# A change to a kernel

A Trainium2 kernel in raw Bass. Each change is traced through the code before it is run; then its result is given, and at the end why.

## The inputs

From the reference program:

~~~python
D_MODEL = 1024
BATCH = 1
SEQ = 256
DEPTH = 2
N_A_LAYERS = DEPTH // 2
N_B_LAYERS = DEPTH - N_A_LAYERS
EPS = 1e-6
HG_EXPAND = 128
HG_HEADS = D_MODEL // HG_EXPAND
HG_DK = D_MODEL // HG_HEADS
HG_DV = D_MODEL // HG_HEADS
HG_CHUNK = 64
DIL_GROUPS = ((128, 1), (512, 4), (2048, 16))
N_GROUPS = len(DIL_GROUPS)
HEAD_DIM = 128
KV_PER_GROUP = 2
Q_PER_KV = 2
Q_WIDTH = N_GROUPS * KV_PER_GROUP * Q_PER_KV * HEAD_DIM
KV_WIDTH = N_GROUPS * KV_PER_GROUP * HEAD_DIM
ATT_OUT_WIDTH = KV_PER_GROUP * Q_PER_KV * HEAD_DIM
ROT_DIM = HEAD_DIM // 4
ROPE_THETA = 500000.0
Q_BLOCK = 128
PEER_HEADS = 8
PEER_TOPK = 16
N_KEYS = 128
N_EXPERTS = N_KEYS * N_KEYS
PEER_DKEY = 256
PEER_CHUNK = 128
kernel_name = "yoco_hgrn2_dilated_attn_peer"
_drawn_inputs = setup_inputs
def setup_inputs(seed: int = 0) -> dict:
    key = jax.random.key(seed)
    ks = jax.random.split(key, 20)
    nrm = jax.random.normal
    D = D_MODEL
    return {
        "x": nrm(ks[0], (BATCH, SEQ, D), jnp.float32),
        "hgrn_norm": 1.0 + 0.02 * nrm(ks[1], (N_A_LAYERS, D), jnp.float32),
        "hgrn_w_in": nrm(ks[2], (N_A_LAYERS, D, 4 * D), jnp.float32) * D ** -0.5,
        "hgrn_lb_logits": 0.1 * nrm(ks[3], (N_A_LAYERS + 1, D), jnp.float32),
        "hgrn_out_norm": 1.0 + 0.02 * nrm(ks[4], (N_A_LAYERS, HG_DV), jnp.float32),
        "hgrn_w_out": nrm(ks[5], (N_A_LAYERS, D, D), jnp.float32) * D ** -0.5,
        "kv_norm": 1.0 + 0.02 * nrm(ks[6], (D,), jnp.float32),
        "w_kv": nrm(ks[7], (D, 2 * KV_WIDTH), jnp.float32) * D ** -0.5,
        "k_norm": 1.0 + 0.02 * nrm(ks[8], (HEAD_DIM,), jnp.float32),
        "attn_norm": 1.0 + 0.02 * nrm(ks[9], (N_B_LAYERS, D), jnp.float32),
        "w_q": nrm(ks[10], (N_B_LAYERS, D, Q_WIDTH), jnp.float32) * D ** -0.5,
        "q_norm": 1.0 + 0.02 * nrm(ks[11], (N_B_LAYERS, HEAD_DIM), jnp.float32),
        "w_o": nrm(ks[12], (N_B_LAYERS, ATT_OUT_WIDTH, D), jnp.float32) * ATT_OUT_WIDTH ** -0.5,
        "ffn_norm": 1.0 + 0.02 * nrm(ks[13], (DEPTH, D), jnp.float32),
        "peer_w_q": nrm(ks[14], (DEPTH, D, PEER_HEADS * PEER_DKEY), jnp.float32) * D ** -0.5,
        "peer_sub_keys": nrm(ks[15], (DEPTH, 2, N_KEYS, PEER_DKEY // 2), jnp.float32) * (PEER_DKEY // 2) ** -0.5,
        "peer_u": nrm(ks[16], (DEPTH, N_EXPERTS, D), jnp.float32) * D ** -0.5,
        "peer_v": nrm(ks[17], (DEPTH, N_EXPERTS, D), jnp.float32) * PEER_HEADS ** -0.5,
    }
def setup_inputs(seed=0):
    import zlib
    import numpy as np
    out = dict(_drawn_inputs(seed))
    spreads = {}
    factors = {'kv_norm': 5.058, 'k_norm': 6.104, 'attn_norm': 7.297, 'q_norm': 6.089}
    for name, (base, spread) in spreads.items():
        noise = np.random.default_rng([zlib.crc32(name.encode()), seed]).standard_normal(out[name].shape)
        drawn = base * np.exp(spread * noise) if base else spread * noise
        out[name] = __import__('jax').numpy.asarray(drawn.astype(out[name].dtype))
    for name, factor in factors.items():
        out[name] = (out[name] * factor).astype(out[name].dtype)
    return out
~~~

## The kernel

This version passes the check below. Parts that the changes do not touch are left out, as marked.

~~~python
import concourse.bass as bass
from concourse import mybir
from contextlib import ExitStack
F32 = mybir.dt.float32
U32 = mybir.dt.uint32
U8 = mybir.dt.uint8
ALU = mybir.AluOpType
ACT = mybir.ActivationFunctionType
AX = mybir.AxisListType
P = 128
D = 1024
KT_D = D // P
TILES = 2
EPS = 1e-6
HG_HEADS = D // P
# ... lines 16 to 24 left out
TOPK = 16
PART = 2
PARTS = ((0, 1), (1, 1), (2, 2), (4, 2), (6, 2))
N_KEYS = 128
N_EXPERTS = N_KEYS * N_KEYS
PHASES = 4
RING = 8
# ... lines 32 to 47 stand in the diff
LAYER_ROWS = ((*range(W_IN, W_KV), *range(W_P0, W_P1)), (*range(W_KV, W_P0), *range(W_P1, W_END)))
LENT, AHEAD = 7, 3
LENT_FIRST = W_KV
# ... lines 51 to 53 left out
    for layer, t in ((0, 0), (0, 1), (1, 0), (1, 1)):
# ... lines 55 to 68 left out
CHUNKS, HOMES, RINGED, KEPT = place_chunks()
GAIN_ROWS = 5
ROW_HG, ROW_KV, ROW_ATT, ROW_F0, ROW_F1 = range(GAIN_ROWS)
GAIN_HG = GAIN_KV = 0
GAIN_F0 = GAIN_F1 = 1
# ... lines 74 to 80 left out
class Chain:
    def __init__(self, engine, sem):
        self.engine, self.sem, self.n, self.base, self.step = engine, sem, 0, 0, None
    def tick(self, ins):
        self.n += 1
        ins.then_inc(self.sem, 1)
    def link(self, ins):
        self.tick(ins)
        self.engine.wait_ge(self.sem, self.base + self.n if self.step is None else self.step + (self.base + self.n))
# ... lines 90 to 94 left out
def later_half(a, level):
    return a.rearrange("p (b s w) -> p b s w", s=2, w=P >> level)[:, :, 1, :]
class Count:
# ... lines 98 to 103 stand in the diff
        self.met = {}
# ... lines 105 to 107 left out
def build(nc, x_d, wall_d, gains_d, lb_d, headg_d, rope_d, amask_d, lmask_d, ident_d, iota_d, skt_d,
          u_d, v_d, out_d):
    ctx = ExitStack()
    with ctx:
        def sb(name, shape, dt=F32):
            return ctx.enter_context(nc.sbuf_tensor(name, shape, dt))
        def sem(name):
            return ctx.enter_context(nc.semaphore(name))
        u_ring = sb("u_ring", [P, RING, D])
        v_ring = sb("v_ring", [P, RING, D])
        lent = [ring[:, 2 * n:2 * n + 2, :].rearrange("p r d -> p (r d)") for ring in (u_ring, v_ring)
                for n in range(RING // 2)][0:LENT]
# ... lines 120 to 126 stand in the diff
        headg = sb("headg", [P, 3, HD])
        lbl = sb("lbl", [P, 2, HG_HEADS])
        lb_a = sb("lb_a", [P, HG_HEADS])
# ... lines 130 to 136 stand in the diff
        idx_all = sb("idx_all", [P, PHASES * SLOTS], U32)
        gate_all = sb("gate_all", [P, PHASES * SLOTS])
# ... lines 139 to 141 left out
        qT, kT, bT, eT, qe, ke, gi, raw, on, sT, vi, state = (part(n * D, D) for n in range(12))
# ... lines 143 to 160 left out
        xr = sb("xr", [P, TILES])
# ... lines 162 to 168 left out
        ci = sb("ci", [P, PART, TOPK], U32)
        ab = sb("ab", [P, PART, 2, TOPK], U32)
# ... lines 171 to 184 stand in the diff
        bank = [pb("bank0", 512), pb("bank1", 512)]
        tr = pb("tr", D)
        scp = pb("scp", D)
# ... lines 188 to 192 left out
        w_in = [sem(f"w_in{r}") for r in range(WRING)]
# ... lines 194 to 199 left out
        bank_read = sem("bank_read")
        u_in = [sem(f"u_in{r}") for r in range(RING)]
        v_in = [sem(f"v_in{r}") for r in range(RING)]
        u_used = sem("u_used")
        v_used = sem("v_used")
        idx_ready = sem("idx_ready")
        zi_ready = sem("zi_ready")
        ez_ready = sem("ez_ready")
# ... lines 208 to 214 stand in the diff
        act_side = sem("act_side")
# ... lines 216 to 223 left out
        pair_read = sem("pair_read")
# ... lines 225 to 227 left out
        pv_done = sem("pv_done")
# ... lines 229 to 246 stand in the diff
                yield from route(phase)
            parts = {}
# ... lines 249 to 265 left out
        def _(sp):
# ... lines 267 to 273 stand in the diff
                src = wall_d[CHUNKS[n]]
                kind, at = HOMES[n]
                if kind == "ring":
                    if at >= WRING:
                        sp.wait_ge(w_used, WRING + RINGED[at - WRING] + 1)
                    sp.dma_start(w_ring[:, at % WRING, :], src).then_inc(w_in[at % WRING], 16)
                elif kind == "lent":
                    sp.dma_start(lent[at], src).then_inc(lent_in[2 * at // RING], 16)
                elif kind == "ahead":
                    sp.dma_start(ahead[at], src).then_inc(ahead_in, 16)
                elif n in KEPT[0::2]:
                    if n > KEPT[0]:
                        sp.wait_ge(w_used, WRING + KEPT[1] + 1)
                    sp.dma_start(kept[:, :], src).then_inc(kept_in, 16)
# ... lines 288 to 291 left out
            for dst, src in ((on, lmask_d), (headg[:, :, :], headg_d), gain(GAIN_F0, ROW_F0), (skt[:, :, :, :], skt_d),
                             (iota[:, :], iota_d), (h[:, 1, :], x_d[1]), gain(GAIN_ATT, ROW_ATT)):
                sp.dma_start(dst, src).then_inc(later_in, 16)
# ... lines 295 to 298 left out
            at = LENT_FIRST + RING
# ... lines 300 to 302 left out
            sp.wait_ge(mixed, TILES)
            for dst, src in ((amask, amask_d), gain(GAIN_KV, ROW_KV), (rope[:, :, :, :], rope_d)):
                sp.dma_start(dst, src).then_inc(late_in, 16)
            for t in range(TILES):
                stream(at, W_P0 - W_KV)
                at += W_P0 - W_KV
                if t == 0:
                    sp.wait_ge(acc_read, 1)
                    dst, src = gain(GAIN_F1, ROW_F1)
                    sp.dma_start(dst, src).then_inc(gain_in, 16)
# ... lines 313 to 315 left out
            sp.wait_ge(acc_read, PHASES - 1)
            sp.dma_start(out_d[0], h[:, 0, :]).then_inc(stored, 16)
            for c in range(2):
                s = slice(c * 512, (c + 1) * 512)
                sp.wait_ge(acc_read, PHASES + c)
# ... lines 321 to 323 left out
        def _(pool):
            nc.gpsimd.memset(qe, 0.0).then_inc(cleared, 1)
            nc.gpsimd.memset(sT, 0.0).then_inc(cleared, 1)
            pool.sem_inc(u_used, RING)
            pool.sem_inc(v_used, 1 + RING)
            def fetch(ring, table, arrived, n, r):
                slot = n * RING + r
                chunk = r // 2 + (RING // 2 if ring is v_ring else 0)
                if n == 0 and chunk < LENT:
# ... lines 333 to 342 stand in the diff
            for n in range(PHASES * ROUNDS):
                if n % GROUPS == 0:
                    pool.wait_ge(idx_ready, n // GROUPS + 1)
# ... lines 346 to 350 left out
        def _(dve):
# ... lines 352 to 354 left out
            link, tick = chain.link, chain.tick
            count = Count()
            def tt(out, a, b, op):
                return V.tensor_tensor(out, a, b, op)
            def wait_next(sem, n=1):
                dve.wait_ge(sem, count.next(sem.name, n))
# ... lines 361 to 394 left out
            def pair_is_read():
                dve.sem_inc(pair_read, 1)
# ... lines 397 to 410 left out
            def hgrn(t):
                token_rsqrt(t)
                if t == 0:
                    dve.wait_ge(consts_in, 16 * EARLY)
# ... lines 415 to 422 stand in the diff
                wait_next(projected)
# ... lines 424 to 453 left out
                for level in range(LEVELS + 1):
                    if level < LEVELS:
# ... lines 456 to 458 left out
                        link(decay(level + 1, 0, k_dst, kT))
                        dve.sem_inc(operands, 1)
# ... lines 461 to 466 stand in the diff
                    count.pairs += 1
                    if level:
# ... lines 469 to 482 left out
                def gates(c):
                    s = slice(c * 512, (c + 1) * 512)
# ... lines 485 to 490 stand in the diff
                    b3 = heads_of(bT)
                    link(tt(heads_of(eT), b3[:, :, P - 1:P].to_broadcast([P, HG_HEADS, P]), b3, ALU.subtract))
# ... lines 493 to 515 left out
                count.pairs += 1
                if t == 0:
# ... lines 518 to 524 stand in the diff
                cos, sin = (rope[:, t, m:m + 1, :].to_broadcast([P, n, HALF_ROT]) for m in range(2))
                tick(tt(rp[:, 0, 0:n, :], x1, cos, ALU.mult))
# ... lines 527 to 536 left out
            def attention(t):
                if t == 0:
                    dve.wait_ge(late_in, 16 * LATE)
                dve.wait_ge(acc_read, t + 1)
# ... lines 541 to 566 stand in the diff
                        link(V.reciprocal(rt[:, j:j + 1], den[:, j - 1:j]))
# ... lines 568 to 579 left out
                dve.sem_inc(bank_read, 1)
# ... lines 581 to 587 stand in the diff
                        (link if op is ops[-1] and m is of[-1] else tick)(op(m))
            def key_part(p):
                lo, heads = PARTS[p]
                if p < 3:
                    wait_next(projected)
                pairs = [(n, a) for n in range(heads) for a in range(2)]
                sc = lambda m: s_all[:, lo + m[0], m[1], :]
                first = lambda a, m: a[:, m[0], m[1], 0:8]
                last = lambda a, m: a[:, m[0], m[1], 8:16]
# ... lines 597 to 605 left out
            def pair_part(phase, p):
                layer, t = PHASE_OF[phase]
                lo, heads = PARTS[p]
                dve.wait_ge(transposed, count.normed)
                hot_n = hot[:, 0:2 * heads * TOPK, :]
                each([lambda n: V.max(cs[:, n, 0:8], cand[:, n, :])], range(heads))
# ... lines 612 to 619 stand in the diff
                tick(V.tensor_scalar(ab[:, 0:heads, 0, :], ci[:, 0:heads, :], 4, None, ALU.logical_shift_right))
                link(V.tensor_scalar(ab[:, 0:heads, 1, :], ci[:, 0:heads, :], TOPK - 1, None, ALU.bitwise_and))
                link(V.tensor_copy(abf[:, 0:heads, :, :], ab[:, 0:heads, :, :]))
                link(tt(hot_n, over(abf[:, 0:heads, :, :].rearrange("p n a k -> p (n a k)"), TOPK),
                        iota[:, :].unsqueeze(1).to_broadcast([P, 2 * heads * TOPK, TOPK]), ALU.is_equal))
                h4 = hot_n.rearrange("p (m k) n -> p m k n", k=TOPK)
# ... lines 626 to 646 stand in the diff
                    dve.wait_ge(gain_in, 16)
                for first, width, of, _ in PIECES[layer]:
                    s = slice(first, first + width)
                    count.chunks += of
                    dve.wait_ge(w_used, WRING + count.chunks)
                    hc = h[:, t, s]
# ... lines 653 to 659 stand in the diff
                dve.sem_inc(mixed, 1)
                token_rsqrt(t)
                link(V.tensor_copy(xr[:, t:t + 1], rs[:, 0:1]))
# ... lines 663 to 689 stand in the diff
                return (attention if layer else hgrn)(t)
            def gather(phase, lo, hi):
                layer, t = PHASE_OF[phase]
                first = phase * ROUNDS + lo
                def round_of(i, n):
# ... lines 695 to 704 stand in the diff
                    gate = (first + n) * RING
                    gate = gate_all[:, gate:gate + RING] if i is None else gate_all[:, bass.ds(i * (GROUPS * RING) + gate, RING)]
# ... lines 707 to 709 left out
                    rows.link(tt(zi[:, c], zi[:, c], z[:, c], ALU.mult))
                    dve.sem_inc(zi_ready, 1)
# ... lines 712 to 725 stand in the diff
                        for n in range(GROUPS):
                            round_of(i, n)
                    rows.leave((hi - lo) // GROUPS)
                else:
# ... lines 730 to 749 stand in the diff
            dve.wait_ge(x_in, 16)
            run(gather, mixer, route)
        @block.scalar
        def _(act):
            A = nc.scalar
            chain = Chain(act, act_side)
            link, tick = chain.link, chain.tick
            count = Count()
            def wait_next(sem, n=1):
                act.wait_ge(sem, count.next(sem.name, n))
# ... lines 760 to 772 left out
            def take_bank(chunks, *moves):
                count.chunks += chunks
                act.wait_ge(w_used, WRING + count.chunks)
                source = bank[count.banks % 2]
# ... lines 777 to 779 left out
                act.sem_inc(bank_read, 1)
# ... lines 781 to 835 left out
            def attention(t):
# ... lines 837 to 846 left out
                tokens = slice(t * P, (t + 1) * P)
# ... lines 848 to 866 left out
                count.banks += 1
                take_transposes((xT[:, 0:4, :].rearrange("p n t -> p (n t)"), tr[:, 0:512]))
# ... lines 869 to 882 stand in the diff
                def queries(c):
                    take_bank(2, (qpT[layer][:, 4 * c:4 * c + 4, :].rearrange("p n t -> p (n t)"), 0, 512, ACT.Copy, 1.0))
                def scores(c):
# ... lines 886 to 889 left out
                    act.sem_inc(bank_read, 1)
                    count.banks += 1
                def head(n):
# ... lines 893 to 897 left out
                    act.sem_inc(bank_read, 1)
                    count.banks += 1
                    act.sem_inc(projected, 1)
                for first, width, _, at in PIECES[layer]:
                    take_transposes((xT[:, first // P:(first + width) // P, :].rearrange("p n t -> p (n t)"),
                                     tr[:, at:at + width]))
# ... lines 904 to 916 stand in the diff
                yield rest(phase)
            def mixer(phase):
                layer, t = PHASE_OF[phase]
                return (attention if layer else hgrn)(t)
            def gather(phase, lo, hi):
                first = phase * ROUNDS + lo
                def round_of(i, n):
# ... lines 924 to 929 stand in the diff
                        tick(A.activation(h[:, earlier, 0:512], acc[:, 0:512], ACT.Copy))
                        link(A.activation(h[:, earlier, 512:D], acc[:, 512:D], ACT.Copy))
                        act.sem_inc(acc_read, 1)
# ... lines 933 to 941 stand in the diff
                        for n in range(GROUPS):
# ... lines 943 to 950 left out
        def _(pe):
            M = nc.tensor.matmul
            count = Count()
            def wait_next(sem, n=1):
                pe.wait_ge(sem, count.next(sem.name, n))
            def transpose(blocks):
                if count.transposes:
                    pe.wait_ge(transposes_read, count.transposes)
# ... lines 959 to 965 stand in the diff
                wait_next(to_transpose)
                transpose(blocks)
            def transpose_part(blocks, n, at):
                wait_next(to_transpose)
                pe.wait_ge(transposes_read, count.transposes - min(n, 1))
# ... lines 971 to 986 stand in the diff
                kind, at = HOMES[n]
                if kind == "ring":
                    pe.wait_ge(w_in[at % WRING], 16 * (at // WRING + 1))
                    return w_ring[:, at % WRING, :]
                if kind == "lent":
                    pe.wait_ge(lent_in[2 * at // RING], 16 * LENT_OF[2 * at // RING])
# ... lines 993 to 996 left out
                pe.wait_ge(kept_in, 16 * (at + 1))
# ... lines 998 to 1003 left out
            def lent_read(chunks):
                pe.wait_ge(w_used, WRING + LENT_FIRST + chunks)
# ... lines 1006 to 1024 left out
            def hgrn(t):
                def scores(level):
                    wait_next(operands)
                    if count.pairs >= 2:
                        pe.wait_ge(pair_read, count.pairs - 1)
# ... lines 1030 to 1059 left out
                pe.wait_ge(pair_read, count.pairs)
# ... lines 1061 to 1070 left out
                if t == 0:
                    wait_next(to_transpose)
# ... lines 1073 to 1079 stand in the diff
                for c in range(2):
                    transpose_part(width(on)[4 * c:4 * c + 4], c, c * 512)
# ... lines 1082 to 1098 left out
            def attention(t):
# ... lines 1100 to 1115 left out
                def score(j):
                    pe.wait_ge(pair_read, count.pairs)
# ... lines 1118 to 1145 left out
                yield
# ... lines 1147 to 1163 stand in the diff
                    turn_of[c] = count.banks
                def scores(c):
                    out = take_turn()
                    pe.wait_ge(bank_read, turn_of[c])
# ... lines 1168 to 1171 left out
                def head(n):
# ... lines 1173 to 1186 left out
                    pe.wait_ge(bank_read, turn)
# ... lines 1188 to 1190 left out
                head(0)
# ... lines 1192 to 1204 stand in the diff
                return (attention if layer else hgrn)(t)
            level_buffers = ((qe, ke), (xn[:, :], raw))
            def gather(phase, lo, hi):
# ... lines 1208 to 1231 stand in the diff
                            round_of(i, n)
                else:
# ... lines 1234 to 1248 stand in the diff
    import numpy as np
# ... lines 1250 to 1260 left out
    gains = np.stack([get["hgrn_norm"][0], get["kv_norm"], get["attn_norm"][0], get["ffn_norm"][0], get["ffn_norm"][1]])
    headg = np.ascontiguousarray(np.broadcast_to(
        np.stack([get["hgrn_out_norm"][0], get["k_norm"], get["q_norm"][0]])[None], (P, 3, HD)))
    lbl = get["hgrn_lb_logits"].reshape(2, HG_HEADS, P).transpose(2, 0, 1)
    skt = get["peer_sub_keys"].transpose(3, 0, 1, 2)
    tokens = TILES * P
# ... lines 1267 to 1278 left out
    for level in range(1, LEVELS + 1):
        w = P >> level
        level_masks.append((i // (2 * w) == j // (2 * w)) & ((i // w) % 2 == 1) & ((j // w) % 2 == 0))
    lmask = np.stack(level_masks, 1).astype(np.float32).reshape(P, -1)
    iota = np.ascontiguousarray(np.broadcast_to(np.arange(TOPK, dtype=np.float32), (P, TOPK)))
    nc = bacc.Bacc("TRN2", target_bir_lowering=False, num_devices=1)
    arrays, args = {}, []
    for name, a in dict(
            x=get["x"].reshape(TILES, P, D), wall=wall, gains=gains, lb=lbl, headg=headg, rope=rope, amask=amask,
            lmask=lmask, ident=np.eye(P, dtype=np.float32), iota=iota, skt=skt,
            u=get["peer_u"].reshape(-1, D), v=get["peer_v"].reshape(-1, D)).items():
        a = np.ascontiguousarray(a)
        arrays[f"in_{name}"] = a
        args.append(nc.dram_tensor(f"in_{name}", a.shape, mb.dt.from_np(a.dtype), kind="ExternalInput").ap())
    args.append(nc.dram_tensor("out_0", (TILES, P, D), mb.dt.float32, kind="ExternalOutput").ap())
# ... lines 1294 to 1296 left out
~~~

## The check

Each version is built for the chip and then run in the instruction-level simulator with its race detector on. The run must end, and the outputs must be finite and agree with the reference within bounds. A version can fail by a data race, a semaphore race, a deadlock, NaN or inf, wrong values, a read of memory that it has not written, or a refusal by the build. The simulator fills memory that was never written with NaN and refuses most reads of bytes that still belong to an earlier tile.

## Change 1, to the kernel above

~~~diff
--- before.py
+++ after.py
@@ -32,16 +32,15 @@
 GROUPS = TOPK // RING
 ROUNDS = HEADS * GROUPS
 SLOTS = HEADS * TOPK
-WRING = 4
+WRING = 3
 CHUNK = 2048
-LAST_ROWS = 5
-VECTOR_ROUNDS, VECTOR_ROWS = (*range(12, 16), *range(28, 32), *range(44, 48)), 2
+PACK = 4
+TOK = P // PACK
 GELU_CUBE = 0.044715
 GELU_SCALE = 0.7978845608028654
 LOWEST = -3.0e38
 EARLY, LATER, LATE = 3, 7, 3
 ROW_LINKS = 4
-PSUM_ROUNDS = 6
 PIECES = (((0, 512, 2, 0), (512, 256, 1, 512), (768, 256, 1, 0)), ((0, 512, 1, 0), (512, 512, 1, 512)))
 RSQRT_SEED = float(0x5F3759DF)
 W_IN, W_OUT, W_KV, W_Q, W_O, W_P0, W_P1, W_END = 0, 16, 20, 26, 32, 34, 42, 50
@@ -98,6 +97,8 @@
     def __init__(self):
         self.chunks = 0
         self.banks = 0
+        self.parts = 0
+        self.alone = -1
         self.transposes = 0
         self.normed = 0
         self.pairs = 0
@@ -120,7 +121,8 @@
         kept = sb("kept", [P, CHUNK])
         w_ring = sb("w_ring", [P, WRING, CHUNK])
         h = sb("h", [P, TILES, D])
-        xp = sb("xp", [P, TILES, D])
+        xp = sb("xp", [P, D])
+        xrep = sb("xrep", [P, PACK, D])
         xn = sb("xn", [P, D])
         xT = sb("xT", [P, KT_D, P])
         gains = sb("gains", [P, 3, D])
@@ -130,7 +132,8 @@
         lb_b = sb("lb_b", [P, HG_HEADS])
         rope = sb("rope", [P, TILES, 2, HALF_ROT])
         lmask = sb("lmask", [P, LEVELS + 1, P], U8)
-        ident = sb("ident", [P, P])
+        ident = sb("ident", [P, P])[:, :]
+        stack = sb("stack", [P, TOK])[:, :]
         iota = sb("iota", [P, TOPK])
         ones = sb("ones", [P, P])
         skt = sb("skt", [P, 2, 2, N_KEYS])
@@ -171,14 +174,14 @@
         abf = sb("abf", [P, PART, 2, TOPK])
         hot = xn[:, :].rearrange("p (m n) -> p m n", n=TOPK)
         ef = sb("ef", [P, PART, 2, TOPK])
-        en = sb("en", [P, PART, TOPK])
+        flat = sb("flat", [P, 2, PART * TOPK])
         gsum = sb("gsum", [P, PART])
         z = sb("z", [P, TOPK])
         zi = sb("zi", [P, TOPK])
         ez = sb("ez", [P, TOPK])
         gz = sb("gz", [P, TOPK])
         act_w = sb("act_w", [P, TOPK])
-        diag = sb("diag", [P, RING, P])
+        diag = sb("diag", [P, RING, TOK])
         def pb(name, width):
             return ctx.enter_context(nc.psum_tensor(name, [P, width], F32))
         acc = pb("acc", D)
@@ -208,7 +211,6 @@
         act_ready = sem("act_ready")
         diag_ready = sem("diag_ready")
         acc_done = sem("acc_done")
-        row_added = sem("row_added")
         acc_read = sem("acc_read")
         dve_rows = sem("dve_rows")
         dve_side = sem("dve_side")
@@ -229,18 +231,18 @@
         scored = sem("scored")
         cleared = sem("cleared")
         factor_ready = sem("factor_ready")
+        stack_ready = sem("stack_ready")
+        slots_ready = sem("slots_ready")
+        slots_turned = sem("slots_turned")
+        xn_ready = sem("xn_ready")
+        rep_full = sem("rep_full")
+        rep_read = sem("rep_read")
         mixed = sem("mixed")
         stored = sem("stored")
         PHASE_OF = [(0, 0), (0, 1), (1, 0), (1, 1)]
         block = ctx.enter_context(nc.Block())
-        def by_vector(n):
-            return VECTOR_ROWS * sum(m < n for m in VECTOR_ROUNDS)
-        def first_for_pe(n):
-            return VECTOR_ROWS if n in VECTOR_ROUNDS else 0
-        def worked_by_pe(n, r):
-            return n * RING + r + 1 - by_vector(n) - first_for_pe(n)
-        def rows_for_pe(phase, n):
-            return RING - LAST_ROWS if phase == PHASES - 1 and n == ROUNDS - 1 else RING
+        def by_token(a, c):
+            return a[c * TOK:(c + 1) * TOK]
         def run(rows_of, mixer, route):
             def side(phase):
                 yield from mixer(phase)
@@ -267,7 +269,7 @@
             def gain(n, row):
                 return gains[:, n, :], gains_d[row:row + 1, :].to_broadcast([P, D])
             sp.dma_start(h[:, 0, :], x_d[0]).then_inc(x_in, 16)
-            for dst, src in (gain(GAIN_HG, ROW_HG), (ident[:, :], ident_d), (lbl[:, :, :], lb_d)):
+            for dst, src in (gain(GAIN_HG, ROW_HG), (ident, ident_d), (lbl[:, :, :], lb_d)):
                 sp.dma_start(dst, src).then_inc(consts_in, 16)
             sp.sem_inc(w_used, WRING)
             def load(n):
@@ -333,10 +335,8 @@
                     pool.wait_ge(lent_free, chunk + 1)
                 if ring is u_ring:
                     pool.wait_ge(u_used, slot + 1)
-                elif n - 1 in VECTOR_ROUNDS and r < VECTOR_ROWS:
-                    pool.wait_ge(row_added, by_vector(n - 1) + r + 1)
                 else:
-                    pool.wait_ge(v_used, slot + 2 - by_vector(n))
+                    pool.wait_ge(v_used, slot + 2)
                 nc.gpsimd.indirect_dma_start(
                     out=ring[:, r, :], out_offset=None, in_=table,
                     in_offset=bass.IndirectOffsetOnAxis(ap=idx_all[:, slot:slot + 1], axis=0)).then_inc(arrived[r], 16)
@@ -415,8 +415,13 @@
                 scale_gain(t, GAIN_HG, xn[:, :], rs[:, 0:1])
                 if t == 0:
                     lower_bound()
-                yield
-                yield
+                    link(V.tensor_reduce(stack, ident.rearrange("p (c m) -> p m c", c=PACK), AX.X, ALU.add))
+                    dve.sem_inc(stack_ready, 1)
+                count.banks += 1
+                yield
+                count.banks += 2
+                yield
+                count.banks += 2
                 if t == 0:
                     dve.wait_ge(later_in, 16 * LATER)
                     link(V.tensor_copy(lmask[:, :, :].rearrange("p l t -> p (l t)"), on))
@@ -461,6 +466,7 @@
                         if level + 2 <= LEVELS:
                             exponents(level + 2)
                     if level % 2 == 0:
+                        count.banks += 1 if level < 4 else 0
                         yield
                     from_pe()
                     pair = (scp, tr)[count.pairs % 2]
@@ -485,6 +491,7 @@
                     gate_by(gi[:, s], on[:, s])
                     g3 = heads_of(gi[:, s], HG_HEADS // 2)
                     link(tt(g3, g3, headg[:, 0:1, :].to_broadcast([P, HG_HEADS // 2, HD]), ALU.mult))
+                count.banks += 1
                 wait_next(projected, 2)
                 gates(0)
                 if t == 0:
@@ -518,7 +525,6 @@
                     dve.sem_inc(arena_free, 1)
                 yield
                 count.chunks += 16
-                count.banks += 8
             def rotate(x, n, t):
                 x3 = heads_of(x, n)
                 x1, x2 = x3[:, :, 0:HALF_ROT], x3[:, :, HALF_ROT:2 * HALF_ROT]
@@ -541,26 +547,31 @@
                 token_rsqrt(t)
                 link(V.tensor_copy(hr[:, :], rs[:, 0:1]))
                 scale_gain(t, GAIN_KV, xn[:, :], hr[:, :])
-                yield
+                count.banks += 1
+                yield
+                count.banks += 2
                 yield
                 dve.wait_ge(transposed, count.transposes)
                 scale_gain(t, GAIN_ATT, xn[:, :], hr[:, :])
+                count.banks += 1
                 yield
                 wait_next(projected)
                 norm_heads(ks, NKH, 1)
                 rotate(ks, NKH, t)
                 dve.sem_inc(to_transpose, 1)
                 count.transposes += 1
+                count.banks += 2
                 yield
                 wait_next(projected)
                 norm_heads(qs, NQH, 2)
                 rotate(qs, NQH, t)
                 dve.sem_inc(to_transpose, 1)
                 count.transposes += 2
+                count.banks += 1
                 yield
                 nk = P * (t + 1)
                 mask = amask[:, 0:3 * P] if t == 0 else amask[:, 3 * P:9 * P]
-                o = bank[(count.banks + 6) % 2]
+                o = bank[(count.banks - 1) % 2]
                 for j in range(NJH + 1):
                     if j > 0:
                         wait_next(pv_done)
@@ -581,7 +592,6 @@
                 dve.sem_inc(to_transpose, 1)
                 yield
                 count.chunks += 12
-                count.banks += 7
             def each(ops, of):
                 for op in ops:
                     for m in of:
@@ -612,8 +622,8 @@
                 each([lambda n: V.max_index(ci[:, n, 0:8], cs[:, n, 0:8], cand[:, n, :]),
                       lambda n: V.match_replace(cand[:, n, :], cs[:, n, 0:8], cand[:, n, :], LOWEST)], range(heads))
                 each([lambda n: V.max(cs[:, n, 8:16], cand[:, n, :])], range(heads))
-                g3 = gate_all[:, phase * SLOTS + lo * TOPK:phase * SLOTS + (lo + heads) * TOPK]\
-                    .rearrange("p (n k) -> p n k", n=heads)
+                m = heads * TOPK
+                g3 = flat[:, 1, 0:m].rearrange("p (n k) -> p n k", n=heads)
                 tick(tt(g3, cs[:, 0:heads, :], cs[:, 0:heads, 0:1].to_broadcast([P, heads, TOPK]), ALU.subtract))
                 each([lambda n: V.max_index(ci[:, n, 8:16], cs[:, n, 8:16], cand[:, n, :])], range(heads))
                 ask()
@@ -626,21 +636,24 @@
                 link(tt(h4, h4, tif[:, 0:heads, :, :].rearrange("p n a k -> p (n a) k").unsqueeze(2)
                         .to_broadcast([P, 2 * heads, TOPK, TOPK]), ALU.mult))
                 link(V.tensor_reduce(ef[:, 0:heads, :, :].rearrange("p n a k -> p (n a k)"), hot_n, AX.X, ALU.add))
-                link(V.scalar_tensor_tensor(out=en[:, 0:heads, :], in0=ef[:, 0:heads, 0, :], scalar=float(N_KEYS),
-                                            in1=ef[:, 0:heads, 1, :],
+                link(V.scalar_tensor_tensor(out=flat[:, 0, 0:m].rearrange("p (n k) -> p n k", n=heads), in0=ef[:, 0:heads, 0, :],
+                                            scalar=float(N_KEYS), in1=ef[:, 0:heads, 1, :],
                                             op0=ALU.mult, op1=ALU.add))
-                V.tensor_scalar(idx_all[:, phase * SLOTS + lo * TOPK:phase * SLOTS + (lo + heads) * TOPK],
-                                en[:, 0:heads, :].rearrange("p n k -> p (n k)"), float(layer * N_EXPERTS), None, ALU.add)\
-                    .then_inc(idx_ready, heads)
-            def gate_part(phase, p):
-                lo, heads = PARTS[p]
-                g3 = gate_all[:, phase * SLOTS + lo * TOPK:phase * SLOTS + (lo + heads) * TOPK]\
-                    .rearrange("p (n k) -> p n k", n=heads)
+                tick(V.tensor_scalar(flat[:, 0, 0:m], flat[:, 0, 0:m], float(layer * N_EXPERTS), None, ALU.add))
                 answer()
                 link(V.tensor_reduce(gsum[:, 0:heads], g3, AX.X, ALU.add))
                 link(V.reciprocal(gsum[:, 0:heads], gsum[:, 0:heads]))
                 link(V.scalar_tensor_tensor(out=g3, in0=g3, scalar=0.5, in1=over(gsum[:, 0:heads], TOPK), op0=ALU.mult,
                                             op1=ALU.mult))
+                dve.sem_inc(slots_ready, 1)
+                count.parts += 1
+                turned = bank[count.banks % 2]
+                count.banks += 1
+                dve.wait_ge(slots_turned, count.parts)
+                first = phase * SLOTS + lo * TOPK
+                V.tensor_copy(idx_all[:, first:first + m], turned[:, 0:m]).then_inc(idx_ready, heads)
+                link(V.tensor_copy(gate_all[:, first:first + m], turned[:, m:2 * m]))
+                dve.sem_inc(bank_read, 1)
             def route(phase):
                 layer, t = PHASE_OF[phase]
                 if phase == TILES:
@@ -653,7 +666,7 @@
                     link(tt(hc, hc, bank[count.banks % 2][:, 0:width], ALU.add))
                     dve.sem_inc(bank_read, 1)
                     count.banks += 1
-                    link(tt(xp[:, t, s], hc, gains[:, (GAIN_F0, GAIN_F1)[layer], s], ALU.mult))
+                    link(tt(xp[:, s], hc, gains[:, (GAIN_F0, GAIN_F1)[layer], s], ALU.mult))
                     count.transposes += 1
                     dve.sem_inc(to_transpose, 1)
                 count.normed = count.transposes
@@ -663,27 +676,23 @@
                 dve.sem_inc(factor_ready, 1)
                 yield
                 dve.wait_ge(transposed, count.normed)
-                for c in range(2):
-                    s = slice(c * 512, (c + 1) * 512)
-                    (link if c else tick)(V.tensor_scalar(scp[:, s], xp[:, t, s], xr[:, t:t + 1], None, ALU.mult))
-                if phase + 1 < PHASES:
-                    link(V.tensor_scalar(xp[:, t, :], xp[:, t, :], xr[:, t:t + 1], None, ALU.mult))
+                link(V.tensor_scalar(xp[:, :], xp[:, :], xr[:, t:t + 1], None, ALU.mult))
+                dve.sem_inc(xn_ready, 1)
                 count.chunks += 8
-                count.banks += 10
+                count.banks += 5
                 key_part(0)
                 pair_part(phase, 0)
-                yield
-                gate_part(phase, 0)
+                count.banks += 3
+                yield
                 key_part(1)
                 pair_part(phase, 1)
+                count.banks += 2
                 yield rest(phase)
             def rest(phase):
-                gate_part(phase, 1)
                 for p in range(2, len(PARTS)):
                     key_part(p)
                     yield
                     pair_part(phase, p)
-                    gate_part(phase, p)
                     yield
             def mixer(phase):
                 layer, t = PHASE_OF[phase]
@@ -695,10 +704,11 @@
                     at = lambda per, value: value if i is None else i * (GROUPS * per) + value
                     g = (lo + n) % GROUPS
                     c = slice(g * RING, (g + 1) * RING)
-                    tokens = scp[:, :] if phase + 1 == PHASES or lo + n < PSUM_ROUNDS else xp[:, t, :]
                     for r in range(RING):
+                        if lo + n == 0 and r < PACK:
+                            dve.wait_ge(rep_read, PACK * phase + r + 1)
                         dve.wait_ge(u_in[r], at(16, 16 * (first + n + 1)))
-                        V.scalar_tensor_tensor(out=u_ring[:, r, :], in0=u_ring[:, r, :], scalar=1.0, in1=tokens,
+                        V.scalar_tensor_tensor(out=u_ring[:, r, :], in0=u_ring[:, r, :], scalar=1.0, in1=xrep[:, r % PACK, :],
                                                op0=ALU.mult, op1=ALU.mult,
                                                accum_out=z[:, g * RING + r:g * RING + r + 1]).then_inc(u_used, 1)
                     dve.wait_ge(u_used, at(RING, RING + (first + n + 1) * RING))
@@ -712,14 +722,6 @@
                     dve.wait_ge(ez_ready, at(1, first + n + 1))
                     V.scalar_tensor_tensor(out=act_w[:, c], in0=ez[:, c], scalar=1.0, in1=gz[:, c], op0=ALU.add,
                                            op1=ALU.mult).then_inc(act_ready, 1)
-                    for r in range(first_for_pe(first + n)):
-                        at_row = by_vector(first + n) + r
-                        dve.wait_ge(act_ready, first + n + 1)
-                        dve.wait_ge(v_in[r], 16 * (first + n + 1))
-                        if at_row:
-                            dve.wait_ge(row_added, at_row)
-                        V.scalar_tensor_tensor(out=h[:, t, :], in0=v_ring[:, r, :], scalar=act_w[:, g * RING + r:g * RING + r + 1],
-                                               in1=h[:, t, :], op0=ALU.mult, op1=ALU.add).then_inc(row_added, 1)
                 if hi - lo > GROUPS:
                     with dve.Fori(0, (hi - lo) // GROUPS) as i:
                         rows.enter(i, ROW_LINKS * GROUPS)
@@ -730,20 +732,10 @@
                     for n in range(hi - lo):
                         round_of(None, n)
                 if hi == ROUNDS and phase + 1 == PHASES:
-                    r0 = RING - LAST_ROWS
-                    last = v_ring[:, r0, :]
-                    weight = lambda r: act_w[:, TOPK - RING + r:TOPK - RING + r + 1]
-                    dve.wait_ge(act_ready, PHASES * ROUNDS)
-                    dve.wait_ge(v_in[r0], 16 * PHASES * ROUNDS)
-                    link(V.tensor_scalar(last, last, weight(r0), None, ALU.mult))
-                    for r in range(r0 + 1, RING):
-                        dve.wait_ge(v_in[r], 16 * PHASES * ROUNDS)
-                        link(V.scalar_tensor_tensor(out=last, in0=v_ring[:, r, :], scalar=weight(r), in1=last,
-                                                    op0=ALU.mult, op1=ALU.add))
                     dve.wait_ge(acc_done, phase + 1)
                     for c in range(2):
                         s = slice(c * 512, (c + 1) * 512)
-                        link(tt(h[:, t, s], acc[:, s], last[:, s], ALU.add))
+                        link(V.tensor_copy(h[:, t, s], acc[:, s]))
                         dve.sem_inc(acc_read, 1)
             level_buffers = ((qe, ke), (xn[:, :], raw))
             link(V.memset(ones[:, :], 1.0))
@@ -869,14 +861,14 @@
                 count.chunks += 2
                 count.banks += 2
                 yield
-            def route_part(phase, p):
-                lo, heads = PARTS[p]
-                g = gate_all[:, phase * SLOTS + lo * TOPK:phase * SLOTS + (lo + heads) * TOPK]
+            def route_part(p):
+                g = flat[:, 1, 0:PARTS[p][1] * TOPK]
                 give(g, g, ACT.Exp)
             def rest(phase):
                 for p in range(2, len(PARTS)):
                     yield
-                    route_part(phase, p)
+                    route_part(p)
+                    count.banks += 1
                     yield
             def route(phase):
                 layer, t = PHASE_OF[phase]
@@ -904,13 +896,15 @@
                 head(0)
                 head(1)
                 yield
-                route_part(phase, 0)
+                route_part(0)
                 queries(1)
+                count.banks += 1
                 queries(2)
                 scores(1)
                 scores(2)
                 yield
-                route_part(phase, 1)
+                route_part(1)
+                count.banks += 1
                 queries(3)
                 scores(3)
                 act.sem_inc(projected, 1)
@@ -924,6 +918,14 @@
                     at = lambda per, value: value if i is None else i * (GROUPS * per) + value
                     g = (lo + n) % GROUPS
                     c = slice(g * RING, (g + 1) * RING)
+                    if lo + n == 0:
+                        if phase == 0:
+                            act.wait_ge(stack_ready, 1)
+                        act.wait_ge(u_used, RING + SLOTS * phase)
+                        for m in range(PACK):
+                            act.wait_ge(rep_full, PACK * phase + m + 1)
+                            source = (scp, tr)[m % 2]
+                            A.activation(xrep[:, m, :], source[:, :], ACT.Copy).then_inc(rep_read, 1)
                     if phase and lo + n == 0:
                         earlier = PHASE_OF[phase - 1][1]
                         act.wait_ge(acc_done, phase)
@@ -933,9 +935,9 @@
                     act.wait_ge(zi_ready, at(1, first + n + 1))
                     A.activation(ez[:, c], zi[:, c], ACT.Tanh, scale=GELU_SCALE).then_inc(ez_ready, 1)
                     act.wait_ge(act_ready, at(1, first + n + 1))
-                    for r in range(first_for_pe(first + n), rows_for_pe(phase, lo + n)):
-                        act.wait_ge(v_used, at(RING, (first + n) * RING + r + 2 - by_vector(first + n)))
-                        A.activation(diag[:, r, :], ident[:, :], ACT.Copy,
+                    for r in range(RING):
+                        act.wait_ge(v_used, at(RING, (first + n) * RING + r + 2))
+                        A.activation(diag[:, r, :], stack, ACT.Copy,
                                      scale=act_w[:, g * RING + r:g * RING + r + 1]).then_inc(diag_ready, 1)
                 if hi - lo > GROUPS:
                     with act.Fori(0, (hi - lo) // GROUPS) as i:
@@ -959,7 +961,7 @@
                 if count.pairs:
                     pe.wait_ge(pair_read, count.pairs)
                 for n, src in enumerate(blocks):
-                    ins = nc.tensor.transpose(tr[:, n * P:(n + 1) * P], src, ident[:, :])
+                    ins = nc.tensor.transpose(tr[:, n * P:(n + 1) * P], src, ident)
                 ins.then_inc(transposed, 1)
                 count.transposes += 1
             def transpose_new(blocks):
@@ -971,16 +973,36 @@
                 if n == 0:
                     pe.wait_ge(pair_read, count.pairs)
                 for m, src in enumerate(blocks):
-                    ins = nc.tensor.transpose(tr[:, at + m * P:at + (m + 1) * P], src, ident[:, :])
+                    ins = nc.tensor.transpose(tr[:, at + m * P:at + (m + 1) * P], src, ident)
                 ins.then_inc(transposed, 1)
                 count.transposes += 1
             def width(a):
                 return [a[:, n * P:(n + 1) * P] for n in range(KT_D)]
             def take_turn():
                 if count.banks >= 2:
-                    pe.wait_ge(bank_read, count.banks - 1)
+                    pe.wait_ge(bank_read, count.banks - (0 if count.alone == count.banks else 1))
                 count.banks += 1
                 return bank[(count.banks - 1) % 2]
+            def turn_slots(p):
+                m = 2 * PARTS[p][1] * TOPK // PACK
+                pe.wait_ge(bank_read, count.banks)
+                out = take_turn()
+                count.alone = count.banks
+                wait_next(slots_ready)
+                heads = PARTS[p][1]
+                x = flat[:, :, 0:heads * TOPK].rearrange("p a (q s) -> p a q s", s=PACK)
+                y = out[:, 0:PACK * m].rearrange("p (a q c) -> p a q c", a=2, c=PACK)
+                for c in range(PACK):
+                    for s in range(PACK):
+                        ins = M(by_token(y, s)[:, :, :, c], by_column(ident, c), x[:, :, :, s], start=True, stop=True)
+                ins.then_inc(slots_turned, 1)
+            def by_column(a, c):
+                return a[:, c * TOK:(c + 1) * TOK]
+            def replicate(m):
+                for s in (slice(0, 512), slice(512, D)):
+                    for g in range(PACK):
+                        ins = M(by_token((scp, tr)[m % 2], g)[:, s], by_column(ident, m), xp[:, s], start=True, stop=True)
+                ins.then_inc(rep_full, 1)
             def next_chunk():
                 n = count.chunks
                 count.chunks += 1
@@ -1073,7 +1095,7 @@
                     pe.wait_ge(transposes_read, count.transposes)
                     pe.wait_ge(pair_read, count.pairs - 1)
                     for n in range(HG_HEADS):
-                        ins = nc.tensor.transpose(tr[:, n * P:(n + 1) * P], ke[:, n * P:(n + 1) * P], ident[:, :])
+                        ins = nc.tensor.transpose(tr[:, n * P:(n + 1) * P], ke[:, n * P:(n + 1) * P], ident)
                     ins.then_inc(transposed, 1)
                     count.transposes += 1
                 yield
@@ -1147,17 +1169,18 @@
             def transpose_probs(blocks):
                 pe.wait_ge(transposes_read, count.transposes)
                 for n, src in enumerate(blocks):
-                    ins = nc.tensor.transpose(tr[:, n * P:(n + 1) * P], src, ident[:, :])
+                    ins = nc.tensor.transpose(tr[:, n * P:(n + 1) * P], src, ident)
                 ins.then_inc(transposed, 1)
                 count.transposes += 1
             def rest(phase):
                 for p in range(2, len(PARTS)):
                     yield
+                    turn_slots(p)
                     yield
             def route(phase):
                 layer, t = PHASE_OF[phase]
                 for n, (first, width, _, at) in enumerate(PIECES[layer]):
-                    transpose_part([xp[:, t, c:c + P] for c in range(first, first + width, P)], n, at)
+                    transpose_part([xp[:, c:c + P] for c in range(first, first + width, P)], n, at)
                 turn_of = {}
                 def queries(c):
                     project(1, True)
@@ -1192,13 +1215,20 @@
                 head(1)
                 yield
                 queries(1)
+                turn_slots(0)
                 queries(2)
                 scores(1)
                 scores(2)
                 yield
+                turn_slots(1)
                 queries(3)
                 scores(3)
                 count.next(projected.name, 3)
+                pe.wait_ge(xn_ready, phase + 1)
+                pe.wait_ge(transposes_read, count.transposes)
+                pe.wait_ge(pair_read, count.pairs)
+                replicate(0)
+                replicate(1)
                 yield rest(phase)
             def mixer(phase):
                 layer, t = PHASE_OF[phase]
@@ -1208,24 +1238,30 @@
                 layer, t = PHASE_OF[phase]
                 first = phase * ROUNDS + lo
                 halves = [slice(0, 512), slice(512, D)]
-                h_last = any(phase * ROUNDS <= n < (phase + 1) * ROUNDS for n in VECTOR_ROUNDS)
                 def round_of(i, n):
                     at = lambda per, value: value if i is None else i * (GROUPS * per) + value
-                    count_of = rows_for_pe(phase, lo + n)
-                    for r in range(first_for_pe(first + n), count_of):
-                        pe.wait_ge(diag_ready, at(RING, worked_by_pe(first + n, r)))
-                        pe.wait_ge(v_in[r], at(16, 16 * (first + n + 1)))
-                        for s in halves:
-                            ins = M(acc[:, s], diag[:, r, :], v_ring[:, r, s], start=h_last and lo + n == 0 and r == 0,
-                                    stop=not h_last and hi == ROUNDS and n == hi - lo - 1 and r == count_of - 1)
-                        ins.then_inc(v_used, 1)
+                    last = hi == ROUNDS and n == hi - lo - 1
+                    for q in range(0, RING, PACK):
+                        for half, s in enumerate(halves):
+                            for r in range(q, q + PACK):
+                                if half == 0:
+                                    pe.wait_ge(diag_ready, at(RING, (first + n) * RING + r + 1))
+                                    pe.wait_ge(v_in[r], at(16, 16 * (first + n + 1)))
+                                ins = M(by_token(acc, r % PACK)[:, s], diag[:, r, :], v_ring[:, r, s], start=False,
+                                        stop=last and q + PACK == RING)
+                                if half == 1:
+                                    ins.then_inc(v_used, 1)
                 if lo == 0:
+                    for m in range(2, PACK):
+                        pe.wait_ge(rep_read, PACK * phase + m - 1)
+                        replicate(m)
+                    pe.wait_ge(rep_read, PACK * (phase + 1))
                     pe.wait_ge(mixed, phase + 1)
                     pe.wait_ge(state_read, 1)
                     if phase:
                         pe.wait_ge(acc_read, phase)
-                    for s in halves if not h_last else ():
-                        M(acc[:, s], ident[:, :], h[:, t, s], start=True, stop=False)
+                    for s in halves:
+                        M(acc[:, s], ident, h[:, t, s], start=True, stop=False)
                 if hi - lo > GROUPS:
                     with pe.Fori(0, (hi - lo) // GROUPS) as i:
                         for n in range(GROUPS):
@@ -1234,15 +1270,8 @@
                     for n in range(hi - lo):
                         round_of(None, n)
                 if hi == ROUNDS:
-                    pe.wait_ge(v_used, 1 + RING + SLOTS * (phase + 1) - (RING - rows_for_pe(phase, ROUNDS - 1))
-                               - by_vector(ROUNDS * (phase + 1)))
-                    if h_last:
-                        pe.wait_ge(row_added, by_vector(ROUNDS * (phase + 1)))
-                        for s in halves:
-                            ins = M(acc[:, s], ident[:, :], h[:, t, s], start=False, stop=True)
-                        ins.then_inc(acc_done, 1)
-                    else:
-                        pe.sem_inc(acc_done, 1)
+                    pe.wait_ge(v_used, 1 + RING + SLOTS * (phase + 1))
+                    pe.sem_inc(acc_done, 1)
             pe.wait_ge(consts_in, 16 * EARLY)
             run(gather, mixer, route)
 def kernel(**inputs):
~~~

### Trace

1. The diff in its order.
 - Constants: `WRING` 4→3; `PACK = 4`, `TOK = 32`; the vector-row and last-row constants go.
 - `Count`: `parts`, `alone`.
 - SBUF: `xp` loses its tile dimension; `xrep` [P,4,1024]; `stack`; `ident` becomes an AP; `en` goes; `flat` is new; `diag` is 32 wide.
 - Semaphores: `row_added` goes; `stack_ready`, `slots_ready`, `slots_turned`, `xn_ready`, `rep_full`, `rep_read` are new.
 - Pool: one `v_used` wait for every value row.
 - DVE: `stack` is built, bank counts are spread over the yields, indices and gates pass through a PSUM bank, `xp` is scaled in place, rounds read `xrep`.
 - ACT: bank counts, Exp on `flat`, copies of `scp`/`tr` into `xrep`, `diag` from `stack`.
 - PE: `turn_slots`, `replicate`, `acc` addressed by quadrant, simpler ending.

2. Mapping of slots. In `turn_slots`, `by_token(y, s)[:, :, :, c]` receives `by_column(ident, c)`.T @ `x[:, :, :, s]`. Row 32s+tok, column (a,q,c) thus holds token 32c+tok, slot 4q+s. With one head, m=8 and the output is 32 columns: 16 indices, 16 gates. DVE's own m is 16, so `turned[:, 0:m]` and `turned[:, m:2*m]` match. With two heads it is 64 columns, 32 and 32. Ring row r has c=r%4, as `xrep[:, r % PACK, :]` and `by_token(acc, r % PACK)` expect.

3. Do repeated `start=True` matmuls in one quadrant spoil results? The Trainium skill's PSUM page says such a start clears written-bits and not data over bank × quadrant. Every output is complete after one matmul, so c=1 leaves the c=0 data. The accumulating case differs: `M(acc[:, s], ident, h[:, t, s], start=True, stop=False)` covers all four quadrants first, then all packed matmuls use `start=False`. They add. Outputs start at 0, 32, 64, 96 with 32 columns, which are legal column tiles.

4. `stack[p,m]` sums `ident[p,32c+m]` over c, which is 1 where p%32=m. `diag` scales row p by its weight. The matmul sums the four partitions s*32+tok into token tok of group r%4. `replicate(m)` writes `xp[32m+tok]` into all four quadrants, matching the gathered rows. The maths holds. Indices stay below 32768; multiplication by one and zeros keeps them exact in fp32 before the U32 copy.

5. `stack` first read: ACT waits `stack_ready` 1 in phase 0 before any `diag`; DVE increments it after the linked reduce, itself after `consts_in`. Written before read.

6. `flat`: DVE writes gates, then indices; ACT's Exp lies between `ask()` and `answer()`; the index add is ticked and the later `link` covers it before `slots_ready`. PE waits the next `slots_ready`. The next part overwrites `flat` only after DVE has waited `slots_turned` for `count.parts`. Closed.

7. Can DVE wait for an Exp that ACT issues a stage too late? Previously `gate_part` stood one yield later for parts 0 and 1. DVE route yields once after `factor_ready`, then has `pair_part(phase, 0)`; ACT yields after `head(1)`, then has `route_part(0)`; PE yields, then `queries(1)`, `turn_slots(0)`. All are stage two. Stage three has part 1 on all three. In `rest`, DVE has `key_part`, yield, `pair_part`, yield; ACT and PE have yield, work, yield. They line up, and for part 0 ACT's Exp precedes the bank read that PE needs before the turn. No cycle.

8. Bank parity. PE route: h0 twice, h1 twice, q1 = 5, turn, q2,s1,s2 = 3, turn, q3,s3 = 2. DVE has 5, turn, 3, turn, 2. ACT adds one after `queries(1)`, and one after `route_part(1)` before `queries(3)`. Equal. hgrn: 1+2+2, levels 0 and 2 give 2, then 1: 8, the removed constant. Attention: 1+2+1+2+1 = 7, and `count.banks - 1` equals the old start+6. Whether each partial count equals PE's at the same yield rests on PE hgrn and attention lines left out; so does whether the attention output bank is taken before a yield where a turn falls.

9. `bank_read` has ACT and DVE as incrementers. `turn_slots` first waits for every earlier bank, and `count.alone` makes the next `take_turn` wait for the turned bank fully. So no increment stands in for another around a turn. DVE's index copy is not chained, but the later gate copy is; the Trainium skill gives VectorE's queue as strict FIFO, and the index copy's reading is ahead of it.

10. `xrep` reuse. Phase 1: ACT waits `u_used` ≥ 8+128 = 136, all phase-0 row products done. Phase 0 waits 8, Pool's own increment. DVE waits `rep_read` 4·phase+r+1 for r = 0..3 in round 0. At phase 3, r=3, that is 16, ACT's sixteenth copy. Closed.

11. `scp`/`tr`: before `replicate(0)` and `(1)` PE waits `xn_ready`, `transposes_read`, `pair_read`. `replicate(2)` overwrites `scp` after `rep_read` 4p+1, `replicate(3)` overwrites `tr` after 4p+2; then PE waits 4p+4 before later work. ACT reads each after `rep_full` 4p+m+1. ACT on one tensor and PE on the other are different banks. `xp` is scaled only after `transposed` reaches `count.normed`; its next write is in the next route, behind DVE's round 0 that needed all four copies, provided the left-out `run` places the first gather piece before the next side's route.

12. Would `lo + n == 0` inside a `Fori` repeat the copies? The existing `acc_read` increment under the same test would repeat too in phases 1 to 3, so their first pieces cannot be loops. Phase 0's piece bounds are in left-out lines.

13. `v_used`: starts at 9. Slot k of `diag` waits k+2, meaning k-7 slots done, so slot k-8 is finished. Slot 0 waits 2, slot 8 waits 10, slot 511 waits 513. Pool uses the same bound. PE increments only on half 1 of each r, after its half 0 in order. Half 1 of r=0 follows half 0 of r=3, but diag rows 0..3 need only slots eight back, so no cycle. The final wait is 9+128(phase+1), exact. `PE` then increments `acc_done`.

14. End: ACT adds 3 to `acc_read`, DVE adds 4 and 5; SP waits 3, 4, 5. `h[:, t, s]` is copied from finished `acc`. `row_added` has no printed user left.

15. `WRING` 3: load `at` waits for the consumption of ring chunk at-3, and PE waits `w_in[at % 3]` at 16·(at//3+1). Initial `w_used` is 3 and all waits use `WRING +`. A 512-wide bank takes two chunks, so three slots suffice. The F1 gain sits after a stream whose last load needs only earlier chunks.

16. Space: xp −4096, xrep +16384, w_ring −8192, diag −3072, stack +128, en −128, flat +256: +1280 bytes. The total cannot be formed from the printed lines.

17. No fault found. The riskiest new access is DVE's read of `turned` by its own bank parity during `rest`; route counts and totals agree, and the alone-wait in `take_turn` protects the bank, though partial mixer counts rest on unseen lines. Next is `xrep`, closed by `act.wait_ge(u_used, RING + SLOTS * phase)`. The forecast is a pass.

Verdict before the run: it passes the check (chance of passing: 80 in 100).

### Result

The version passed the check.

## Why change 1 passed

A near version deadlocked:

~~~text
DeadlockException: Deadlock detected!
simulate(): machine quiescent with 44 timeline(s) still parked — deadlock:
  core 0 I-12123: parked on SemWait { wait: SyncWait { sync_type: semaphore, id: 140, ant_name: Some("acc_read"), wait_mode: sem_ge_imm, wait_value: Some(1), wait_reg: None }, receive_overhead_ns: 29 }
  core 0 I-1387: parked on SemWait { wait: SyncWait { sync_type: semaphore, id: 132, ant_name: Some("u_used"), wait_mode: sem_ge_imm, wait_value: Some(139), wait_reg: None }, receive_overhead_ns: 8 }
[cut]
~~~

From that version to this one (the hunks that bear on the fault; 6 others are left out):

~~~diff
--- before.py
+++ after.py
@@ -1248,4 +1253,8 @@
                                     ins.then_inc(v_used, 1)
                 if lo == 0:
+                    for m in range(2, PACK):
+                        pe.wait_ge(rep_read, PACK * phase + m - 1)
+                        replicate(m)
+                    pe.wait_ge(rep_read, PACK * (phase + 1))
                     pe.wait_ge(mixed, phase + 1)
                     pe.wait_ge(state_read, 1)
@@ -1254,8 +1263,4 @@
                     for s in halves:
                         M(acc[:, s], ident, h[:, t, s], start=True, stop=False)
-                    for m in range(2, PACK):
-                        pe.wait_ge(rep_read, PACK * phase + m - 1)
-                        replicate(m)
-                    pe.wait_ge(rep_read, PACK * (phase + 1))
                 if hi - lo > GROUPS:
                     with pe.Fori(0, (hi - lo) // GROUPS) as i:
~~~

The fragile place is the start of each phase. In round 0, ACT first makes four copies into `xrep`, each behind `act.wait_ge(rep_full, PACK * phase + m + 1)`. Only then does it copy out `acc` and increment `acc_read`. In this version PE issues `replicate(2)` and `replicate(3)` behind `rep_read` alone, and meets `pe.wait_ge(acc_read, phase)` afterwards. ACT's four copies can therefore finish, and the read of `acc` follows.

The near version placed that loop after the `acc_read` wait and the identity matmuls. Phase 0 has no such wait. In phase 1, PE waits for `acc_read` 1, ACT waits for `rep_full` 4 + 3 = 7, and only `replicate(2)` behind PE's wait could supply it.

The message fits. After phase 0 `u_used` is 8 + 128 = 136. Copies 0 and 1 let DVE finish rows 0 and 1, giving 138, and row 2 waits for `rep_read` 7. I-1387 waits for 139, likely Pool's fetch of slot 138. I-12123 waits for `acc_read` 1, which is likely PE, though SP and DVE have waits of that value too. The deciding rule comes from the code: a wait must not stand ahead, in its engine's stream, of the work that its own increment depends on. The changes to `stack` do not bear on this cycle.

The trace in hindsight. The forecast was right. Steps 10, 11 and 13 decided it with waits that recount correctly, but the phase-start cycle was never tested. Step 11 set out the `rep_read` waits and ended with "then PE waits 4p+4 before later work", without asking whether ACT's later `acc_read` increment and PE's wait for it could close a loop. Step 15 is too broad in one remark: the two 512-wide pieces in `PIECES[1]` take one chunk each, not two; the ring waits that it recounts do not depend on this. Step 8's partial counts in the mixers, step 11's placing of the first gather piece and step 12's piece bounds rested on left-out lines; the pass settles them for the simulator. Step 9's claim that the index copy's reading is ahead was inferred from queue order; the run raised no race there, and that settles nothing for the chip.

To carry over. When a change adds a producer-consumer handshake at a point where the same two engines already exchange another semaphore, write both engines' waits and increments in program order for the first phase in which every wait is present, here phase 1, and look for a loop.
